# Hierarchical MoE block: three statically placed experts with 64-row tiles instead of two with 128 rows, with matching load order, slot rotation, scatter indices and overflow capacities

A Trainium2 kernel in Tile, reviewed for correctness before it was run.

## The reference

~~~python
import jax, jax.numpy as jnp
from jax import lax
import numpy as np
D_MODEL = 1024
BATCH = 1
SEQ = 512
DEPTH = 1
CHUNK = 64
CONV_CH = D_MODEL
CONV_WIDTH = 31
SG_WIDTH = D_MODEL
SG_HEADS = 8
SG_HEAD_DIM = SG_WIDTH // SG_HEADS
SG_BLOCK = 128
N_GROUPS = 4
EXPERTS_PER_GROUP = 8
N_EXPERTS = N_GROUPS * EXPERTS_PER_GROUP
TOP_K = 2
D_EXPERT = D_MODEL // 2
EXPERT_BLOCK = 256
IN_COLS = 2 * CONV_CH + 2 * SG_WIDTH + 2 * D_MODEL
EPS = 1e-6
kernel_name = "hybrid_conformer_gmlp_hmoe_block"
def rms_norm(x, g):
    xf = x.astype(jnp.float32)
    y = xf * lax.rsqrt(jnp.mean(xf * xf, axis=-1, keepdims=True) + EPS)
    return (y * g.astype(jnp.float32)).astype(x.dtype)
def layer_norm(x, g, b):
    xf = x.astype(jnp.float32)
    mu = jnp.mean(xf, axis=-1, keepdims=True)
    var = jnp.mean(jnp.square(xf - mu), axis=-1, keepdims=True)
    y = (xf - mu) * lax.rsqrt(var + EPS)
    return (y * g.astype(jnp.float32) + b.astype(jnp.float32)).astype(x.dtype)
def conformer_conv_branch(a, conv_w, conv_b, ln_g, ln_b, w_o, b_o):
    a1, a2 = jnp.split(a, 2, axis=-1)
    a = a1 * jax.nn.sigmoid(a2)
    kern = conv_w[:, None, :]
    y = lax.conv_general_dilated(
        a, kern, window_strides=(1,), padding=[(CONV_WIDTH - 1, 0)],
        dimension_numbers=("NWC", "WIO", "NWC"), feature_group_count=CONV_CH) + conv_b
    y = jax.nn.silu(layer_norm(y, ln_g, ln_b))
    return y @ w_o + b_o
def spatial_gating_branch(z, ln_g, ln_b, w_s, b_s, w_o, b_o):
    z = jax.nn.gelu(z, approximate=False)
    u, v = jnp.split(z, 2, axis=-1)
    v = layer_norm(v, ln_g, ln_b)
    bsz, seq, _ = v.shape
    n_blk = seq // SG_BLOCK
    v = v.reshape(bsz, n_blk, SG_BLOCK, SG_HEADS, SG_HEAD_DIM)
    blk = np.arange(SG_BLOCK) // CHUNK
    mask = jnp.asarray(blk[:, None] >= blk[None, :])
    w = w_s * mask[None].astype(w_s.dtype)
    sv = jnp.einsum("hqk,bnkhc->bnqhc", w, v) + b_s.T[:, :, None]
    s = u * sv.reshape(bsz, seq, SG_WIDTH)
    return s @ w_o + b_o
def hierarchical_moe(h, w_rg, b_rg, w_re, b_re, w_gate, w_up, w_down):
    bsz, seq, d = h.shape
    n_tok = bsz * seq
    xt = h.reshape(n_tok, d)
    g_logits = (xt @ w_rg + b_rg).astype(jnp.float32)
    g_prob = jax.nn.softmax(g_logits, axis=-1)
    g_sel = jnp.argmax(g_logits, axis=-1)
    g_w = jnp.take_along_axis(g_prob, g_sel[:, None], axis=-1)
    e_logits = (xt @ w_re + b_re).astype(jnp.float32).reshape(n_tok, N_GROUPS, EXPERTS_PER_GROUP)
    e_logits = jnp.take_along_axis(e_logits, g_sel[:, None, None], axis=1)[:, 0]
    top_v, top_i = lax.top_k(e_logits, TOP_K)
    e_w = jax.nn.softmax(top_v, axis=-1) * g_w
    expert_id = g_sel[:, None] * EXPERTS_PER_GROUP + top_i
    n_assign = n_tok * TOP_K
    flat_e = expert_id.reshape(-1)
    order = jnp.argsort(flat_e)
    sorted_e = flat_e[order]
    sorted_tok = order // TOP_K
    sorted_w = e_w.reshape(-1)[order]
    counts = jnp.bincount(flat_e, length=N_EXPERTS)
    starts = jnp.cumsum(counts) - counts
    padded = ((counts + EXPERT_BLOCK - 1) // EXPERT_BLOCK) * EXPERT_BLOCK
    pad_ends = jnp.cumsum(padded)
    pad_starts = pad_ends - padded
    dest = pad_starts[sorted_e] + jnp.arange(n_assign) - starts[sorted_e]
    n_blocks = -(-n_assign // EXPERT_BLOCK) + N_EXPERTS
    cap = n_blocks * EXPERT_BLOCK
    x_pad = jnp.zeros((cap, d), h.dtype).at[dest].set(xt[sorted_tok])
    block_e = jnp.minimum(
        jnp.searchsorted(pad_ends, jnp.arange(n_blocks) * EXPERT_BLOCK, side="right"), N_EXPERTS - 1)
    def run_block(args):
        xb, e = args
        return (jax.nn.silu(xb @ w_gate[e]) * (xb @ w_up[e])) @ w_down[e]
    y_pad = lax.map(run_block, (x_pad.reshape(n_blocks, EXPERT_BLOCK, d), block_e)).reshape(cap, d)
    y = y_pad[dest] * sorted_w[:, None].astype(h.dtype)
    out = jnp.zeros((n_tok, d), h.dtype).at[sorted_tok].add(y)
    return out.reshape(bsz, seq, d)
def setup_inputs(seed: int = 0) -> dict:
    key = jax.random.key(seed)
    ks = jax.random.split(key, 28)
    L, D = DEPTH, D_MODEL
    nrm = lambda k, shape, s: jax.random.normal(k, shape, jnp.float32) * s
    return {
        "x": nrm(ks[0], (BATCH, SEQ, D), 1.0),
        "norm_mix_g": 1.0 + nrm(ks[1], (L, D), 0.02),
        "w_in": nrm(ks[2], (L, D, IN_COLS), D ** -0.5),
        "b_in": nrm(ks[3], (L, IN_COLS), 0.02),
        "conv_w": nrm(ks[4], (L, CONV_WIDTH, CONV_CH), CONV_WIDTH ** -0.5),
        "conv_b": nrm(ks[5], (L, CONV_CH), 0.02),
        "conv_ln_g": 1.0 + nrm(ks[6], (L, CONV_CH), 0.02),
        "conv_ln_b": nrm(ks[7], (L, CONV_CH), 0.02),
        "w_conv_out": nrm(ks[8], (L, CONV_CH, D), CONV_CH ** -0.5),
        "b_conv_out": nrm(ks[9], (L, D), 0.02),
        "sg_ln_g": 1.0 + nrm(ks[10], (L, SG_WIDTH), 0.02),
        "sg_ln_b": nrm(ks[11], (L, SG_WIDTH), 0.02),
        "w_sg": nrm(ks[12], (L, SG_HEADS, SG_BLOCK, SG_BLOCK), SG_BLOCK ** -0.5),
        "b_sg": 1.0 + nrm(ks[13], (L, SG_HEADS, SG_BLOCK), 0.02),
        "w_sg_out": nrm(ks[14], (L, SG_WIDTH, D), SG_WIDTH ** -0.5),
        "b_sg_out": nrm(ks[15], (L, D), 0.02),
        "w_out": nrm(ks[16], (L, D, D), D ** -0.5),
        "b_out": nrm(ks[17], (L, D), 0.02),
        "norm_ffn_g": 1.0 + nrm(ks[18], (L, D), 0.02),
        "w_router_group": nrm(ks[19], (L, D, N_GROUPS), D ** -0.5),
        "b_router_group": nrm(ks[20], (L, N_GROUPS), 0.01),
        "w_router_expert": nrm(ks[21], (L, D, N_EXPERTS), D ** -0.5),
        "b_router_expert": nrm(ks[22], (L, N_EXPERTS), 0.01),
        "w_expert_gate": nrm(ks[23], (L, N_EXPERTS, D, D_EXPERT), D ** -0.5),
        "w_expert_up": nrm(ks[24], (L, N_EXPERTS, D, D_EXPERT), D ** -0.5),
        "w_expert_down": nrm(ks[25], (L, N_EXPERTS, D_EXPERT, D), D_EXPERT ** -0.5),
        "norm_final_g": 1.0 + nrm(ks[26], (D,), 0.02),
    }
def reference(x, norm_mix_g, w_in, b_in, conv_w, conv_b, conv_ln_g, conv_ln_b, w_conv_out, b_conv_out,
              sg_ln_g, sg_ln_b, w_sg, b_sg, w_sg_out, b_sg_out, w_out, b_out, norm_ffn_g,
              w_router_group, b_router_group, w_router_expert, b_router_expert,
              w_expert_gate, w_expert_up, w_expert_down, norm_final_g):
    for l in range(DEPTH):
        h = rms_norm(x, norm_mix_g[l])
        proj = h @ w_in[l] + b_in[l]
        a, z, gate_logits = jnp.split(proj, [2 * CONV_CH, 2 * CONV_CH + 2 * SG_WIDTH], axis=-1)
        y_a = conformer_conv_branch(a, conv_w[l], conv_b[l], conv_ln_g[l], conv_ln_b[l],
                                    w_conv_out[l], b_conv_out[l])
        y_b = spatial_gating_branch(z, sg_ln_g[l], sg_ln_b[l], w_sg[l], b_sg[l],
                                    w_sg_out[l], b_sg_out[l])
        g_a, g_b = jnp.split(jax.nn.sigmoid(gate_logits), 2, axis=-1)
        x = x + (g_a * y_a + g_b * y_b) @ w_out[l] + b_out[l]
        h = rms_norm(x, norm_ffn_g[l])
        x = x + hierarchical_moe(h, w_router_group[l], b_router_group[l], w_router_expert[l],
                                 b_router_expert[l], w_expert_gate[l], w_expert_up[l], w_expert_down[l])
    return rms_norm(x, norm_final_g)
_drawn_inputs = setup_inputs
def setup_inputs(seed=0):
    import zlib
    import numpy as np
    out = dict(_drawn_inputs(seed))
    spreads = {}
    factors = {'conv_ln_g': 17.69,
     'conv_ln_b': 19.413,
     'b_conv_out': 13.057,
     'sg_ln_g': 23.862,
     'sg_ln_b': 22.137,
     'b_sg': 21.276,
     'b_router_group': 34.952,
     'b_router_expert': 23.284,
     'norm_final_g': 7.834,
     'conv_b': 2.85,
     'b_sg_out': 8.0,
     'b_out': 7.282,
     'norm_ffn_g': 6.158}
    for name, (base, spread) in spreads.items():
        noise = np.random.default_rng([zlib.crc32(name.encode()), seed]).standard_normal(out[name].shape)
        drawn = base * np.exp(spread * noise) if base else spread * noise
        out[name] = __import__('jax').numpy.asarray(drawn.astype(out[name].dtype))
    for name, factor in factors.items():
        out[name] = (out[name] * factor).astype(out[name].dtype)
    return out
~~~

## The kernel before

This version passed the check below.

Parts that the change does not touch are left out, as marked.

~~~python
from contextlib import ExitStack
import numpy as np
import concourse.bass as bass
import concourse.tile as tile
from concourse import mybir
F32 = mybir.dt.float32
FR = mybir.dt.float32r
I32 = mybir.dt.int32
F16 = mybir.dt.float16
AF = mybir.ActivationFunctionType
ALU = mybir.AluOpType
AX = mybir.AxisListType
PSUM = bass.MemoryType.PSUM
DRAM = bass.MemoryType.DRAM
T, D, NB, KT, H, CW = 512, 1024, 4, 8, 8, 31
NE, NG, EPG, DE = 32, 4, 8, 512
NCH = 36
NS, NBIG, DEEP, NLATE, LATE_AT = 2, 8, 2, 3, -16
NOV, NMID = 14, 18
ORDER = "tsb" * 6 + "t" * 8 + "s" * 4
PJ = (2, 4, 6)
DJ = [j for j in range(8) if j not in PJ]
CN = 96 + CW * len(DJ) + 32 * len(PJ)
EPS = 1e-6
PAD = CW - 1
BIG = 1.0e30
(V_BA1, V_BA2, V_BU, V_BGB, V_BGA, V_BCO, V_BSO, V_CB, V_CG, V_CBB, V_SG, V_SB) = range(12)
R_GM, R_BV, R_GF, R_BO, R_GN, R_BS, R_BR = (0, 1024, 2048, 3072, 4096, 5120, 6144)
ROWS = 6144 + 36
def pack(x, norm_mix_g, w_in, b_in, conv_w, conv_b, conv_ln_g, conv_ln_b, w_conv_out, b_conv_out,
# ... lines 31 to 36 left out
    def proj(w):
        return w[0].reshape(KT, 128, 8, 128).transpose(2, 1, 0, 3)
    def chunk(t0, t1):
        return np.concatenate([t0, t1], axis=2).reshape(128, 2048)
    wco, wso = proj(a["w_conv_out"]), proj(a["w_sg_out"])
    ch = [chunk(win[0, j], win[1, j]) for j in range(8)]
    tok = lambda w: [w.reshape(KT, 128, D)[kh * 4:kh * 4 + 4, :, c * 512:c * 512 + 512].transpose(1, 0, 2).reshape(128, 2048)
                     for c in range(2) for kh in range(2)]
    ch += tok(a["w_in"][0][:, 3 * D:4 * D])
# ... lines 46 to 51 left out
    bi = a["b_in"][0].reshape(6, 8, 128)
    vec = lambda n: a[n][0].reshape(8, 128)
    vs = [bi[0], bi[1], bi[2], bi[5], bi[4], vec("b_conv_out"), vec("b_sg_out"), vec("conv_b"),
          vec("conv_ln_g"), vec("conv_ln_b"), vec("sg_ln_g"), vec("sg_ln_b")]
# ... lines 56 to 70 left out
def body(tc, nc, d, out, dbg=None):
    es = ExitStack()
    pe, act, dve, pool, sp = nc.tensor, nc.scalar, nc.vector, nc.gpsimd, nc.sync
    dbg = dbg or {}
    x, wmix, cst, rows, wsg, wexp = (d[k] for k in ("x", "wmix", "cst", "rows", "wsg", "wexp"))
    def mk(name, bufs=1, **k):
        return es.enter_context(tc.tile_pool(name=name, bufs=bufs, **k))
    keep = mk("keep")
    mp, mq = ExitStack(), ExitStack()
    big = mq.enter_context(tc.tile_pool(name="big", bufs=6))
    wsp = mq.enter_context(tc.tile_pool(name="wsp", bufs=3))
    stg = mq.enter_context(tc.tile_pool(name="stg", bufs=2))
    tmp = mp.enter_context(tc.tile_pool(name="tmp", bufs=2, side="right"))
    ddr = mk("ddr", space=DRAM)
    es.enter_context(tc.manual_schedule())
    h2d = ddr.tile([T, D], F32, name="h2d")
    yd = ddr.tile([2 * T, D], F32, name="yd")
    yo = ddr.tile([2 * T, D], F32, name="yo")
    ident = keep.tile([128, 128], F32, name="ident")
    cs = keep.tile([128, CN + KT * 36], F32, name="cs")
    eps = keep.tile([128, 1], F32, name="eps")
    vec = lambda v, j: cs[:, v * 8 + j:v * 8 + j + 1]
    cw = lambda j, t: cs[:, 96 + DJ.index(j) * CW + t:96 + DJ.index(j) * CW + t + 1]
    wr = cs[:, CN:].rearrange("p (k c) -> p k c", k=KT)
    cpw = cs[:, CN - 32 * len(PJ):CN].rearrange("p (j q) -> p j q", q=32)
    def rowb(c0, n):
        return bass.AP(tensor=rows.tensor, offset=rows.offset + c0, ap=[[0, 128], [1, n]])
    def rsqrt(dst, v, tmp, scale=1.0):
        act.activation(dst, v, AF.Sqrt, bias=eps, scale=scale)
# ... lines 100 to 108 left out
    def acc():
        return ps.tile([128, 512], F32, name="acc", tag="acc")
    def aux():
        return ps2.tile([128, 512], F32, name="aux", tag="aux")
    F, HI, LO = {}, {}, {}
    def stage(i):
        if i < NCH:
            F[i] = stg.tile([128, 2048], F32, name=f"f{i}", tag="f")
            sp.dma_start(F[i], wmix[i])
    def split_into(i, src, np_, he=None):
        hl = wsp.tile([128, 2, 2048], FR, name=f"hl{i}", tag="hl")
# ... lines 120 to 132 left out
        if np_:
            pool.tensor_tensor(LO[i][:, n:], src[:, n:], h[:, n:], ALU.subtract)
    def split(i, np_=1024, he=None):
        if i < NCH:
            split_into(i, F[i], np_, he)
    def w3(i):
        r = lambda t: t.rearrange("p (k c) -> p k c", k=4 if 8 <= i < 12 or i >= 32 else KT)
        return r(HI[i]), r(LO[i])
    xs = big.tile([128, NB, D], F32, name="xs", tag="st")
    gr = tmp.tile([1, D], F32, name="gr", tag="wg", bufs=1)
# ... lines 143 to 151 left out
    vali = keep.tile([128, 8], F32, name="vali")
    slot = keep.tile([128, 128], F32, name="slot")
    i8 = keep.tile([128, NOV], F32, name="i8")
    for t_, pat, base, mul in ((vali, [[128, 8]], 1, 1), (slot, [[1, 128]], 0, 0), (i8, [[1, NOV]], 0, 0)):
        pool.iota(t_, pattern=pat, base=base, channel_multiplier=mul, allow_small_or_imprecise_dtypes=True)
    dve.tensor_scalar(ident, slot, 1.0, vali[:, 0:1], ALU.add, ALU.is_equal)
    desc = keep.tile([128, NE], F32, name="desc")
    pool.iota(desc, pattern=[[-1, NE]], base=NE, channel_multiplier=0, allow_small_or_imprecise_dtypes=True)
    dve.tensor_scalar(desc, desc, 1.0 / 64, None, ALU.mult)
    kre, kce, hf01 = (keep.tile([128, n], F32, name=q) for q, n in (("kre", NE), ("kce", 2), ("hf01", 1)))
    dve.tensor_copy(kre, desc)
    dve.tensor_scalar(kre[:, :NS], desc[:, :NS], 4096.0, None, ALU.add)
    dve.tensor_scalar(kce[:, 0:1], vali[:, 0:1], -1.0 / 64, (NE + 1) / 64.0, ALU.mult, ALU.add)
    dve.tensor_scalar(kce[:, 1:2], vali[:, 0:1], NS + 0.5, 4096.0, ALU.is_le, ALU.mult)
    dve.tensor_tensor(kce[:, 0:1], kce[:, 0:1], kce[:, 1:2], ALU.add)
    dve.tensor_scalar(hf01, vali[:, 0:1], 64.5, None, ALU.is_ge)
    ones = keep.tile([128, 128], F32, name="ones")
    pool.memset(ones, 1.0)
    capr = keep.tile([128, NE], F32, name="capr")
    pool.memset(capr[:, :NBIG], 128.0)
    pool.memset(capr[:, NBIG:NMID], 64.0)
    pool.memset(capr[:, NMID:], 32.0)
    qt4 = keep.tile([128, 1], F32, name="qt4")
    dve.tensor_scalar(qt4, vali[:, 0:1], 32.5, None, ALU.is_ge)
    for q in (64.5, 96.5):
        dve.scalar_tensor_tensor(qt4, vali[:, 0:1], q, qt4, ALU.is_ge, ALU.add)
    gp = [aux(), aux()]
    for hf in range(2):
        pe.matmul(gp[hf], ones[:1], gr[:, hf * 512:hf * 512 + 512], start=True, stop=True)
    sel = keep.tile([128, 32], F32, name="sel")
# ... lines 182 to 184 left out
    tri16 = keep.tile([128, 128], F16, name="tri16")
    ones16 = keep.tile([128, 128], F16, name="ones16")
    ecol = keep.tile([NE, 128], F16, name="ecol")
    dve.tensor_scalar(ecol, slot[:NE], 0.0, vali[:NE, 0:1], ALU.mult, ALU.add)
    dve.tensor_scalar(tri16, slot, 1.0, vali[:, 0:1], ALU.add, ALU.is_gt)
    pool.memset(ones16, 1.0)
    st = tmp.tile([128, 3 * NB + 1], F32, name="st1", tag="st1", bufs=1)
    act.activation(st[:, 3 * NB:], eps, AF.Sqrt)
    def pair(name, dt=FR):
        return [big.tile([128, KT, T], dt, name=f"{name}{q}", tag="st") for q in range(2)]
# ... lines 195 to 199 left out
    def head_a(b):
        sq = tmp.tile([128, D], F32, name="sq", tag="bv", bufs=1)
# ... lines 202 to 222 left out
    head_s(1)
    head_b(0, lambda: split(0, 1024, ((act, 0, 640), (dve, 640, 1408), (pool, 1408, 2048))))
    head_b(1)
    head_a(2)
# ... lines 227 to 230 left out
    SC = {}
    brb = keep.tile([128, 36], F32, name="brb")
    gfp = keep.tile([128, 8], F32, name="gfp")
    def spatial_load():
# ... lines 235 to 237 left out
        SC["wg"] = tmp.tile([128, H, 128], F32, name="wg", tag="wg", bufs=1)
        sp.dma_start(SC["wg"], wsg.rearrange("p (h q) -> p h q", h=H))
        pool.memset(SC["wg"][64:128, :, 0:64], 0.0)
        SC["bv"] = tmp.tile([128, D], F32, name="bv", tag="bv", bufs=1)
        sp.dma_start(SC["bv"], rowb(R_BV, D))
        SC["TT"] = tmp.tile([128, H, 128], F32, name="TT", tag="TT", bufs=1)
# ... lines 244 to 256 left out
    def run_bg(n):
        for _ in range(n):
            live = [q for q in bg if q]
            if not live:
                return
            i = BI[0] % min(len(live), 2)
            live[i].pop(0)()
            BI[0] += 1
    CT = {}
    def conv_load(j):
        ct = big.tile([128, 4096], F32, name=f"ct{j}", tag="st")
        xv = ct[:, :4 * 540].rearrange("p (g u) -> p g u", g=4)
        wv = ct[:, 4 * 540:4 * 540 + 1024].rearrange("p (q c) -> p q c", c=32)
        CT[j] = xv, wv
        pool.memset(xv[:, :, :32], 0.0)
        pool.tensor_tensor(wv, sel.unsqueeze(1).to_broadcast([128, 32, 32]),
                           cpw[:, PJ.index(j)].unsqueeze(2).to_broadcast([128, 32, 32]), ALU.mult)
    def conv_shift(j):
# ... lines 275 to 303 left out
    def mm_tok(p, hi, lo, mv, b, kh):
        n = 0
        bs = slice(b * 128, (b + 1) * 128)
        for k in range(4):
            for w, m in ((hi, 0), (lo, 0), (hi, 1)):
# ... lines 309 to 313 left out
    def unit_a(i):
# ... lines 315 to 317 left out
        if i == 0:
            def part(b, n, w, m):
                bs = slice(b * 256, (b + 1) * 256)
                for p, c in ((p1, 0), (p2, 128)):
                    for k in range(KT):
# ... lines 323 to 342 left out
        sg = tmp.tile([128, T], F32, name="sg", tag="sg")
# ... lines 344 to 350 left out
        if i == 3:
            z = tmp.tile([128, DE], F32, name="z", tag="s1")
# ... lines 353 to 356 left out
    V = keep.tile([128, NB, D], F32, name="V", tag="X")
    vst = tmp.tile([128, NB, 2, 6], F32, name="vst", tag="vst", bufs=1)
    vmv = tmp.tile([128, NB, 2], F32, name="vmv", tag="vmv", bufs=1)
    vrs = tmp.tile([128, 2, NB], F32, name="vrs", tag="vrs", bufs=1)
    VP = {}
# ... lines 362 to 389 left out
    S = {}
    UU = {}
    def unit_u(i):
# ... lines 393 to 396 left out
        for q in range(2):
# ... lines 398 to 402 left out
            u = tmp.tile([128, T], F32, name="u", tag="sg")
# ... lines 404 to 406 left out
    def unit_s(i):
        for q in range(2):
# ... lines 409 to 413 left out
            s1 = tmp.tile([128, NB, 128], F32, name="s1", tag="s1")
# ... lines 415 to 420 left out
    SG = {}
    def unit_g(i, vb):
        hi, lo = w3(i)
        pre(i)
        for q in range(2):
# ... lines 426 to 431 left out
            SG[j] = tmp.tile([128, T], F32, name="sgt", tag="sgt")
            act.activation(SG[j], p, AF.Sigmoid, bias=vec(vb, j))
    def unit_yb(i):
# ... lines 435 to 438 left out
        if i == 17:
            S["mB"] = keep.tile([128, KT, T], F32, name="mB", tag="X")
# ... lines 441 to 446 left out
    def unit_ya(i):
        hi, lo = w3(i)
        pre(i)
        if i == 25:
            S["m"] = [[t[:, q] for q in range(2)] for t in
                      (big.tile([128, 2, KT, T // 2], FR, name=f"mT{g}", tag="st") for g in range(2))]
        for q in range(2):
# ... lines 454 to 456 left out
            m = tmp.tile([128, T], F32, name="m", tag="s1")
# ... lines 458 to 461 left out
    def colsum(src):
# ... lines 463 to 466 left out
        q = tmp.tile([128, T], F32, name="cs", tag="s1")
# ... lines 468 to 483 left out
    def conv_ln_z():
        p = colsum2(S["q"])
        r = tmp.tile([128, 2, T], F32, name="crs", tag="bv", bufs=1)
# ... lines 487 to 517 left out
    m1 = es.enter_context(tc.tile_pool(name="m1", bufs=1, side="right", reuse_waits="tile"))
    X2 = keep.tile([128, NB, D], F32, name="X2", tag="X")
    rbo = m1.tile([128, D], F32, name="rbo", tag="rbo")
# ... lines 521 to 524 left out
    for c in range(4):
        cs_ = slice(c * 256, c * 256 + 256)
        pool.tensor_tensor(X2[:, :, cs_], X2[:, :, cs_], rbo[:, cs_].unsqueeze(1).to_broadcast([128, NB, 256]), ALU.add)
    scr = m1.tile([128, D], F32, name="scr", tag="rbo")
    cused = [0]
    def kt_(shape, name, dt=F32):
        n = int(np.prod(shape)) * (1 if dt == F16 else 2)
        c = cused[0]
        if c + n > 2 * CN:
            return keep.tile([128] + shape, dt, name=name)
# ... lines 535 to 539 left out
    def bc(t, n):
        return t.unsqueeze(len(t.shape)).to_broadcast(list(t.shape) + [n])
    ss, sr, LG = kt_([NB, 2], "ss"), kt_([3, NB], "sr"), kt_([NB, 36], "LG")
    gmx, V8, rk = kt_([NB], "gmx"), kt_([NB, 8], "V8"), kt_([8], "rk")
    A = kt_([2, NB, NE], "A", F16)
    S16 = kt_([NB, NE], "S16", F16)
    P16 = kt_([NB, NE], "P16", F16)
    dve.memset(P16[:, 0], 0.0)
    lgp, tab = acc(), acc()
    tabT = tab[:NE, 128:256]
    h2 = {}
    first = {}
# ... lines 552 to 562 left out
    def out_tr(c, b):
# ... lines 564 to 566 left out
        xTs[c, b] = xT = m1.tile([128, 512], F32, name="x2T", tag=("xh", "xl")[(b + c) % 2])
# ... lines 568 to 579 left out
    def route_norm(b):
        bs = slice(b, b + 1)
        dve.tensor_reduce(sr[:, 0, bs], ss[:, b], AX.X, ALU.add)
        rsqrt(sr[:, 1, bs], sr[:, 0, bs], sr[:, 2, bs], 1.0 / D)
    def route_sel(b):
        bs = slice(b, b + 1)
        t, ov, oh = scratch(b)
        lg = LG[:, b]
# ... lines 588 to 619 left out
    def route_tab(b):
        t, ov, oh = scratch(b)
        for j in range(2):
            pe.matmul(tab[:, :NS], oh[:, j], ov[:, j, :NS], start=b + j == 0, stop=b + j == NB, skip_group_check=True)
            pe.matmul(tabT, ov[:, j], oh[:, j], start=False, stop=b + j == NB, skip_group_check=True)
    def h2_out(b):
        h2[b] = m1.tile([128, D], F32, name=f"h2{b}", tag="ysb", bufs=2)
        act.activation(h2[b], X2[:, b], AF.Copy, scale=sr[:, 1, b:b + 1])
        pool.dma_start(h2d[b * 128:(b + 1) * 128], h2[b])
    steps = [(0, kh, b) for kh in range(2) for b in range(NB)] + [(1, kh, b) for b in range(NB) for kh in range(2)]
    split(34, 1024)
    for n, (c, kh, b) in enumerate(steps):
        out_mm(c, kh, b)
        if n == NB - 1:
            split(35, 1024)
        done = lambda lag, cs_: n >= lag and steps[n - lag][1] and steps[n - lag][0] in cs_
        for lag, f in ((1, out_tr), (2, out_logits)):
            if done(lag, (0, 1)):
                f(steps[n - lag][0], steps[n - lag][2])
        for lag, f in ((1, route_norm), (2, h2_out), (2, route_sel), (4, route_rank), (5, route_tab)):
            if done(lag, (1,)):
                f(steps[n - lag][2])
    mq.close()
    m2 = es.enter_context(tc.tile_pool(name="m2", bufs=1, reuse_waits="tile"))
    cap = [128] * NS + [min(128 if r < NBIG else 64 if r < NMID else 32, 2 * T // (r - NS + 1)) for r in range(NS, NE)]
    order, left = list(range(NS)), {"b": list(range(NS, NBIG)), "s": list(range(NBIG, NMID)), "t": list(range(NMID, NE))}
    for c in ORDER:
        order.append(left[c].pop(0))
    rows_ = lambda r: 128 if r < NBIG else 64 if r < NMID else 32
    loads = [(0, 0), (0, 1), (1, 0), (1, 1), (0, 2), (1, 2), (2, 0), (2, 1)]
    for n in range(3, NE):
        loads += [(n, 0), (n, 1), (n - 1, 2)]
    loads = loads[:-3] + [(NE - 2, 2), ("Y", 0), ("Y", 1)] + [(NE - 1, q) for q in range(3)]
    loads.insert(LATE_AT, ("late", 0))
    SLOTS = (1, 3, 4, 5, 8, 0, 6, 7, 2)
    NSLOT = len(SLOTS)
    W, EV, nld = {}, {}, [0]
    rot, tag_of = [SLOTS[k] for k in (0, 1, 2, 3, 4, 6, 7, 5, 8)], {}
    def wtile(k, t=None):
        if t is None:
            t = rot.pop(0)
            if k >= len(loads) or loads[k][0] != "late":
                rot.append(t)
        tag_of[k] = f"w{t}"
        return m2.tile([128, 4096], F32, name=f"w{k}", tag=f"w{t}")
    lay = sorted(range(NSLOT), key=lambda k: SLOTS[k])
    W0 = {k: wtile(k, SLOTS[k]) for k in lay if SLOTS[k] < 7}
    XG = [m2.tile([128, D], F32, name=f"xg{q}", tag=f"xg{q}") for q in range(2)]
    pads = [m2.tile([128, DE], F32, name=f"pad{q}", tag=q) for q in ("sg", "h")]
    for q in ("hh", "hl"):
        m2.tile([128, DE], F32, name=f"room{q}", tag=q)
    W0.update({k: wtile(k, SLOTS[k]) for k in lay if SLOTS[k] >= 7})
    inflight, scattered = [], []
    after = mybir.DependencyInfo(mybir.DependencyClass.Sync, mybir.DependencyReason.DATA)
    def throttle(ins):
        inflight.append(ins)
        if len(inflight) > DEEP:
            tc.add_manual_dep(ins.ins, inflight[-1 - DEEP].ins.name, after, reason="loads in turn")
    def piece():
        k = nld[0]
        if k >= len(loads) or (loads[k][0] == "Y" and not scattered):
            return
        nld[0] += 1
        n, q = loads[k]
        W[n, q] = W0.pop(k) if k in W0 else wtile(k)
        if n == "late":
            late()
            return
        if n == "Y":
            Y = W[n, q].rearrange("p (b c) -> p b c", b=NB)
            sp.dma_start(Y, yd[q * T:q * T + T].rearrange("(b p) c -> p b c", p=128))
            return
        r = order[n]
        if r < NS:
            throttle(sp.dma_start(W[n, q], wexp[r, q]))
            return
# ... lines 696 to 698 left out
        parts = {(NE - 1, 0): 2, (NE - 1, 1): 4, (NE - 1, 2): 4}.get((n, q), 1)
        v = lambda t: t.rearrange("p (h k) -> p h k", h=1 if q == 2 else 2)
        step = 4096 // parts // (1 if q == 2 else 2)
        for z in range(parts):
            zs = slice(z * step, (z + 1) * step)
            src = wexp[bass.ds(EV[r], 1), q].rearrange("o p (h k) -> p (o h) k", h=1 if q == 2 else 2)
            ins = sp.dma_start(v(W[n, q])[:, :, zs], src[:, :, zs])
            if z == 0:
                throttle(ins)
    for _ in range(3 * NS):
        piece()
    out_tr(1, NB - 1)
# ... lines 711 to 716 left out
    for q in range(2):
        pool.memset(XG[q], 0.0)
    route_sel(NB - 1)
    route_rank(NB - 1)
    route_tab(NB - 1)
    fill = [0, 0]
    def sm(shape):
        n = int(np.prod(shape))
        q = 0 if fill[0] + n <= DE else 1
        v = pads[q][:, fill[q]:fill[q] + n]
        fill[q] += n
        if len(shape) > 1:
            names = "abcd"[:len(shape)]
            v = v.rearrange(f"p ({' '.join(names)}) -> p {' '.join(names)}", **dict(zip(names, shape)))
        return v
    def slots(p, n, gi_, si_):
        tb = sm([3, n])
        dve.tensor_scalar(tb[:, 0], p, 0.0, 8192.0, ALU.is_equal, ALU.mult)
        dve.scalar_tensor_tensor(tb[:, 1], p, -1.0, tb[:, 0], ALU.add, ALU.add)
        dve.tensor_scalar(tb[:, 2], tb[:, 1], float(T), -float(T), ALU.is_ge, ALU.mult)
        dve.tensor_tensor(gi_, tb[:, 1], tb[:, 2], ALU.add)
        if si_ is not None:
            dve.tensor_copy(si_, tb[:, 1])
        return tb[:, 1]
    gi, si = kt_([NE], "gi", I32), kt_([NE], "si", I32)
    eid = kt_([NE], "eid", I32)
    def gather(n):
        if n >= NE:
            return
        r = order[n]
        m = cap[r]
        pool.indirect_dma_start(out=XG[n % len(XG)][:m], out_offset=None, in_=h2d,
                                in_offset=bass.IndirectOffsetOnAxis(ap=gi[:m, r:r + 1], axis=0),
                                bounds_check=T - 1, oob_is_err=False)
    slots(tab[:, :NS], NS, gi[:, :NS], si[:, :NS])
    gather(0)
    gather(1)
    pc = acc()
    pe.matmul(pc[:, :NE], ones16, P16[:, NB - 1], start=True, stop=False)
    pe.matmul(pc[:, :NE], ones16, S16[:, NB - 1], start=False, stop=True)
    pe.matmul(pc[:NE, 64:65], P16[:, NB - 1], ones16[:, :1], start=False, stop=False, skip_group_check=True)
    pe.matmul(pc[:NE, 64:65], S16[:, NB - 1], ones16[:, :1], start=False, stop=True, skip_group_check=True)
    krow, kcol, kr, cnt = sm([NE]), sm([1]), kt_([1], "kr"), sm([1])
    dve.tensor_tensor(krow, pc[:, :NE], kre, ALU.add)
    dve.tensor_tensor(kcol[:NE], pc[:NE, 64:65], kce[:NE, 0:1], ALU.add)
    kg = sm([NE])
    dve.scalar_tensor_tensor(kg[:NE], krow[:NE], kcol[:NE], ones[:NE, :NE], ALU.is_gt, ALU.mult, accum_out=kr[:NE])
    Pm = sm([NE // 2]).bitcast(F16)[:NE]
    dve.tensor_scalar(Pm, slot[:NE, :NE], kr[:NE], None, ALU.is_equal)
    pq = acc()
    pe.matmul(pq[:, :NE], ecol, Pm, start=True, stop=True)
    dve.tensor_scalar(eid, pq[:, :NE], -1.0, None, ALU.add)
    tT = sm([3, 64]).rearrange("p a b -> p (a b)").bitcast(F16).rearrange("p (q s) -> p q s", q=3)[:NE]
    act.activation(tT[:, 0], tabT, AF.Copy)
    for q in (2, 4):
        dve.tensor_copy(tT[:, q // 2].rearrange("p (a b) -> p a b", a=q),
                        tabT[:, :128 // q].unsqueeze(1).to_broadcast([NE, q, 128 // q]))
    pt = acc()
    pe.matmul(pt[:, :NBIG], tT[:, 0], Pm[:, :NBIG], start=True, stop=True)
    pe.matmul(pt[:, NBIG:NMID], tT[:, 1], Pm[:, NBIG:NMID], start=True, stop=True)
    pe.matmul(pt[:, NMID:NE], tT[:, 2], Pm[:, NMID:], start=True, stop=True)
    cc = sm([64]).bitcast(F16)[:NE]
    tb1 = slots(pt[:, NS:NE], NE - NS, gi[:, NS:], None)
    dve.tensor_copy(si[:, NS:NBIG], tb1[:, :NBIG - NS])
    dve.tensor_scalar(si[:, NBIG:NMID], tb1[:, NBIG - NS:NMID - NS], 2.0, hf01, ALU.mult, ALU.add)
    dve.tensor_scalar(si[:, NMID:], tb1[:, NMID - NS:], 4.0, qt4, ALU.mult, ALU.add)
    XG += [m1.tile([128, D], F32, name=f"xg{2 + q}", tag=t) for q, t in enumerate(("gfb", "rbo"))]
    for q in (2, 3):
        pool.memset(XG[q], 0.0)
        gather(q)
    E, XT = {}, {}
    def x_tr(n):
        if n >= NE:
            return
        m = rows_(order[n])
        xg = XG[n % len(XG)]
        XT[n] = xT = m1.tile([128, KT, m], F32, name="xT", tag=("xh", "xl")[n % 2])
        nb = max(1, m * KT // 512)
        kb = KT // nb
        for hf in range(nb):
            p = aux()
            for k in range(kb):
                kk = hf * kb + k
                pe.transpose(p[:, k * m:(k + 1) * m], xg[:m, kk * 128:(kk + 1) * 128], ident[:m, :m])
            pv = p[:, :kb * m].rearrange("p (k t) -> p k t", k=kb)
            ks = slice(hf * kb, hf * kb + kb)
            dve.tensor_tensor(xT[:, ks], pv, bc(gfp[:, ks], m), ALU.mult)
        gather(n + len(XG))
    def up(n, c):
        small, tiny = order[n] >= NBIG, order[n] >= NMID
        if c == 0:
            E[n] = {}
            p = E[n]["p"] = acc()
            E[n]["g"], E[n]["u"] = (p[64:128, :256 if tiny else DE], p[:64, :256 if tiny else DE]) if small else (p, acc())
        w = W[n, c].rearrange("p (q k f) -> p q k f", q=2, k=4)
        for kk in range(4):
            kt = c * 4 + kk
            if tiny:
                for i in range(4):
                    f = i % 2 * 256
# ... lines 817 to 822 left out
    def glu(n):
        m = max(64, rows_(order[n]))
        fw = 256 if order[n] >= NMID else DE
        s_ = m2.tile([128, DE], F32, name="sg", tag="sg")[:m, :fw]
        act.activation(s_, E[n]["g"], AF.Silu)
        E[n]["h"] = h = m2.tile([128, DE], F32, name="h", tag="h")[:m, :fw]
# ... lines 829 to 832 left out
    def h_tr(n):
        m = max(64, rows_(order[n]))
        nk = 2 if order[n] >= NMID else 4
        p = acc()
        for k in range(nk):
            pe.transpose(p[:, k * m:(k + 1) * m], E[n]["h"][:, k * 128:(k + 1) * 128], ident[:m, :m])
        hh = m2.tile([128, nk, m], F32, name="hh", tag="hh")
# ... lines 840 to 849 left out
    def down_tiny(n):
        r = order[n]
        w = W[n, 2].rearrange("p (k f) -> p k f", k=4)
        p = acc()
        for kt in range(4):
            f = kt // 2 * 32
            for i in range(4):
                pe.matmul(p[i * 32:i * 32 + 32, :256], E[n]["hT"][:, kt % 2, f:f + 32], w[:, kt, i * 256:i * 256 + 256],
                          start=kt == 0, stop=kt == 3, skip_group_check=True)
        ysb = m1.tile([128, 256], F32, name="ysb", tag="ysb", bufs=2)
        act.activation(ysb, p[:, :256], AF.Copy)
        pool.indirect_dma_start(out=ydq, out_offset=bass.IndirectOffsetOnAxis(ap=si[:, r:r + 1], axis=0),
                                in_=ysb, in_offset=None, bounds_check=8 * T - 1, oob_is_err=False)
    def down(n):
        small = order[n] >= NBIG
        if order[n] >= NMID:
            down_tiny(n)
            return
        p = acc()
        y = [p[:64], p[64:]] if small else [p, acc()]
        if n >= NE - NLATE:
            late_down(n, y)
            return
        down_mm(n, y)
        ysb = m1.tile([128, 512 if small else D], F32, name="ysb", tag="ysb", bufs=2)
        if small:
            act.activation(ysb, p, AF.Copy)
        else:
            act.activation(ysb[:, :512], y[0], AF.Copy)
            dve.tensor_copy(ysb[:, 512:], y[1])
        r = order[n]
        m = 64 + cap[r] if small else cap[r]
        pool.indirect_dma_start(out=ydh if small else yd,
                                out_offset=bass.IndirectOffsetOnAxis(ap=si[:m, r:r + 1], axis=0),
                                in_=ysb[:m], in_offset=None, bounds_check=(4 if small else 2) * T - 1, oob_is_err=False)
    wt, fs = kt_([4, NB], "wt"), kt_([3, NB], "fs")
    ge, gs = kt_([NB, NG], "ge"), kt_([NB], "gs")
    LT = {"ws": kt_([1], "ws")}
    f1, same = kt_([3], "f1"), m2.tile([128, 128], F32, name="same", tag="hl")
    sv, so = kt_([2, 2], "sv"), kt_([1], "so", I32)
    mx, over = kt_([1], "mx"), kt_([1], "over", I32)
    def route_rest():
        for q in range(NLATE):
            r, h = order[NE - NLATE + q] - NS, (slice(0, 64), slice(64, 128), slice(0, 128))[q]
            dve.tensor_copy(sv[h, q // 2, 0:1], tb1[h, r:r + 1])
        dve.tensor_scalar(sv[:, :, 1], sv[:, :, 0], -float(T), None, ALU.add)
        dve.tensor_scalar(so, gi[:, order[-1]:order[-1] + 1], 2.0, hf01, ALU.mult, ALU.add)
        dve.tensor_copy(cnt[:NE], pc[:NE, 64:65])
        dve.tensor_scalar(cc, slot[:NE], 0.0, cnt[:NE], ALU.mult, ALU.add)
        pe.matmul(pq[:, NE:2 * NE], cc, Pm, start=True, stop=True)
        dve.tensor_tensor(krow, pq[:, NE:2 * NE], capr, ALU.subtract)
        dve.tensor_reduce(mx, krow, AX.X, ALU.max)
        dve.tensor_scalar(over, mx, 0.0, None, ALU.is_gt)
# ... lines 903 to 914 left out
    def late():
# ... lines 916 to 921 left out
        LT["o1"], LT["ot"] = LT["wr"][:, 1], LT["wr"][:, 0, :256].rearrange("p (b s) -> p b s", b=NB)
        pool.iota(LT["io"], pattern=[[1, T]], base=0, channel_multiplier=0, allow_small_or_imprecise_dtypes=True)
    def late_rows(j):
        p = aux()
# ... lines 926 to 945 left out
    def late_down(n, y):
        if n == NE - NLATE:
            LT["c"] = m1.tile([128, 2, DE], F32, name="yc", tag="ysb", bufs=2)
        else:
            y = y[::-1]
        down_mm(n, y)
        h = slice(0, 64) if n == NE - NLATE else slice(64, 128)
        act.activation(LT["c"][h, 0], y[0], AF.Copy)
        act.activation(LT["c"][h, 1], y[1], AF.Copy)
# ... lines 955 to 967 left out
    def finish_b(O, bs):
        for b in bs:
            dve.scalar_tensor_tensor(O[:, b], X2[:, b], fs[:, 1, b:b + 1], LT["gnb"], ALU.mult, ALU.mult)
            sp.dma_start(out[b * 128:(b + 1) * 128], O[:, b])
    for _ in range(NSLOT - 3 * NS):
        piece()
    x_tr(0)
    route_rest()
    for n in range(NE - 1):
# ... lines 977 to 981 left out
        if n:
            down(n - 1)
            piece()
        if n == NE - NLATE:
            scattered.append(True)
        h_tr(n)
        if n in (NE - 7, NE - 6):
            late_rows(n - NE + 7)
        if n in (NE - 5, NE - 4):
            late_oh(n - NE + 5)
    while nld[0] < len(loads):
        piece()
    Y = [W["Y", j] for j in range(2)]
    O = wtile(nld[0]).rearrange("p (b c) -> p b c", b=NB)
# ... lines 996 to 1001 left out
    act.activation(f1[:, 0:1], eps, AF.Sqrt)
    pool.tensor_tensor(X2[:, 3], X2[:, 3], y3, ALU.add)
    for b in (0, 1, 3, 2):
        if b < 3:
# ... lines 1006 to 1028 left out
    o31 = m1.tile([128, DE], F32, name="o31", tag="ysb", bufs=2)
# ... lines 1030 to 1033 left out
    dve.scalar_tensor_tensor(o31, p, f1[:, 1:2], LT["tm"], ALU.mult, ALU.mult)
    pool.indirect_dma_start(out=out.rearrange("t (h c) -> (t h) c", h=2),
                            out_offset=bass.IndirectOffsetOnAxis(ap=so, axis=0), in_=o31, in_offset=None,
                            bounds_check=2 * T - 1, oob_is_err=False)
    def overflow():
        p = acc()
        down_mm(NE - 1, [p[:64], p[64:]])
        y1 = m1.tile([128, DE], F32, name="y1", tag="ysb", bufs=2)
        dve.tensor_copy(y1, p)
        for b in range(NB):
            late_add([LT["o1"][:64], LT["o1"][64:]], [y1[:64], y1[64:]], b)
        kept = [tag_of[loads.index(q)] for q in (("late", 0), (NE - 1, 2))]
        free = [f"w{t}" for t in SLOTS if f"w{t}" not in kept]
        z = m2.tile([128, DE], F32, name="z", tag=free[0])
        pool.memset(z, 0.0)
        zero_rows(yo, z)
        fill[:] = [0, 0]
        pads[:] = [m2.tile([128, DE], F32, name=f"opad{q}", tag=q) for q in ("sg", "h")]
        pn = acc()
        for b in range(NB):
            pe.matmul(pn[:NE, :128], S16[:, b], ones16, start=b == 0, stop=b == NB - 1)
        n16 = m2.tile([128, 2, 128], F16, name="n16", tag="hl")
        nv = n16[:NE, 0]
        ce, cd, ov = sm([1])[:NE], sm([NE // 2]).bitcast(F16)[:NE], sm([128])[:NE]
        dve.tensor_scalar(ce, kr[:NE], NBIG - 0.5, 64.0, ALU.is_lt, ALU.mult)
        t1 = sm([1])[:NE]
        dve.tensor_scalar(t1, kr[:NE], NMID - 0.5, 32.0, ALU.is_lt, ALU.mult)
        dve.tensor_tensor(ce, ce, t1, ALU.add)
        dve.tensor_scalar(ce, ce, 32.0, None, ALU.add)
        dve.tensor_scalar(cd, ident[:NE, :NE], ce, None, ALU.mult)
        dve.tensor_scalar(ov, pn[:NE, :128], ce, None, ALU.subtract)
        dve.tensor_scalar(nv, ov, 0.0, None, ALU.is_gt)
        for c in (128.0, 256.0, 384.0):
            dve.scalar_tensor_tensor(nv, ov, c, nv, ALU.is_gt, ALU.add)
        pb = acc()
        pe.matmul(pb[:, :NE + 1], nv, tri16[:NE, :NE + 1], start=True, stop=True)
        pe.matmul(pb[:, 64:64 + NE], ones16[:NE], cd, start=True, stop=True)
        base, capb = sm([NE + 1]), sm([NE])
# ... lines 1072 to 1075 left out
        pa = m1.tile([128, NOV, NE], F32, name="pa", tag="xh")
# ... lines 1077 to 1089 left out
        oh2 = m1.tile([128, 8, 128], F16, name="oh2", tag="xl")
        dve.tensor_tensor(oh2, slot.unsqueeze(1).to_broadcast([128, 8, 128]), bc(rm, 128), ALU.is_equal)
        ov2 = n16[:, 1, :8 * NOV].rearrange("p (q i) -> p q i", q=8)
        o2 = sm([8, NOV])
        dve.tensor_tensor(o2, i8.unsqueeze(1).to_broadcast([128, 8, NOV]), bc(ob, NOV), ALU.is_equal)
        dve.tensor_tensor(ov2, o2, bc(vali, NOV), ALU.mult)
        p2 = acc()
        for q in range(8):
            pe.matmul(p2[:, :NOV], oh2[:, q], ov2[:, q], start=q == 0, stop=q == 7)
        gi2, si2 = kt_([NOV], "gi2", I32), kt_([NOV], "si2", I32)
        slots(p2[:, :NOV], NOV, gi2, si2)
        ei = sm([NOV])
        dve.tensor_tensor(pa, base[:, 1:].unsqueeze(1).to_broadcast([128, NOV, NE]), bc(i8, NE), ALU.is_le)
        dve.tensor_reduce(ei, pa, AX.X, ALU.add)
        dve.tensor_scalar(ei, ei, float(NE - 1), None, ALU.min)
        wi, wf, p1 = kt_([3, NOV], "wi", I32), sm([NOV]), sm([1])
        dve.tensor_scalar(p1, vali[:, 0:1], -1.0, None, ALU.add)
        for q in range(3):
# ... lines 1108 to 1110 left out
        NR = NE * 384
        def wload(t, q, i):
            pool.indirect_dma_start(out=t, out_offset=None, in_=wrows,
                                    in_offset=bass.IndirectOffsetOnAxis(ap=wi[:, q, i:i + 1], axis=0),
                                    bounds_check=NR - 1, oob_is_err=False)
        for i in range(NOV):
            wp = [m2.tile([128, 4096], F32, name=f"wo{q}", tag=free[3 * (i % 2) + q]) for q in range(3)]
            for q in range(3):
                wload(wp[q], q, i)
            xg = XG[i % 2]
            pool.indirect_dma_start(out=xg, out_offset=None, in_=h2d,
                                    in_offset=bass.IndirectOffsetOnAxis(ap=gi2[:, i:i + 1], axis=0),
                                    bounds_check=T - 1, oob_is_err=False)
            xT = m1.tile([128, KT, 128], F32, name="xTo", tag="xh")
            for hf in range(2):
                p = aux()
                for k in range(4):
                    kk = hf * 4 + k
                    pe.transpose(p[:, k * 128:(k + 1) * 128], xg[:, kk * 128:(kk + 1) * 128], ident)
                ks = slice(hf * 4, hf * 4 + 4)
                dve.tensor_tensor(xT[:, ks], p.rearrange("p (k t) -> p k t", k=4), bc(gfp[:, ks], 128), ALU.mult)
            pg = [acc(), acc()]
# ... lines 1133 to 1136 left out
            h = m2.tile([128, DE], F32, name="ho", tag="h")
# ... lines 1138 to 1142 left out
            hT_ = m2.tile([128, 4, 128], F32, name="hTo", tag="hl")
            dve.tensor_copy(hT_.rearrange("p k t -> p (k t)"), p)
            ysb = m1.tile([128, D], F32, name="yso", tag="ysb", bufs=2)
            wv = wp[2].rearrange("p (k f) -> p k f", k=4)
            for hf in range(2):
# ... lines 1148 to 1150 left out
                act.activation(ysb[:, hf * 512:hf * 512 + 512], y, AF.Copy)
            pool.indirect_dma_start(out=yo, out_offset=bass.IndirectOffsetOnAxis(ap=si2[:, i:i + 1], axis=0),
                                    in_=ysb, in_offset=None, bounds_check=2 * T - 1, oob_is_err=False)
        Yo = [m2.tile([128, 4096], F32, name=f"yo{j}", tag=free[j]) for j in range(2)]
        Oo = m2.tile([128, 4096], F32, name="oo", tag=free[2]).rearrange("p (b c) -> p b c", b=NB)
        gno = m2.tile([128, D], F32, name="gno", tag=free[3])
# ... lines 1157 to 1171 left out
def kernel(**inputs):
# ... lines 1173 to 1176 left out
    d = {k: nc.dram_tensor(f"in_{k}", v.shape, mybir.dt.from_np(v.dtype), kind="ExternalInput").ap()
         for k, v in arrays.items()}
    out = nc.dram_tensor("out", [T, D], F32, kind="ExternalOutput").ap()
# ... lines 1180 to 1184 left out
~~~

## The change

The change starts the expert phase with three experts whose weights load before routing is known, instead of two, and runs each in the packed 64-row form already used for middle-ranked experts. All nine weight slots can then be filled early with static loads. The scatter indices of the static experts now come from the duplicated 64-slot table, because a 64-row expert writes two half rows per token. Capacities, load order, slot rotation, late-expert lookups and the overflow path are adjusted to match.

~~~diff
--- before.py
+++ after.py
@@ -14,11 +14,11 @@
 DRAM = bass.MemoryType.DRAM
 T, D, NB, KT, H, CW = 512, 1024, 4, 8, 8, 31
 NE, NG, EPG, DE = 32, 4, 8, 512
 NCH = 36
-NS, NBIG, DEEP, NLATE, LATE_AT = 2, 8, 2, 3, -16
-NOV, NMID = 14, 18
-ORDER = "tsb" * 6 + "t" * 8 + "s" * 4
+NS, NBIG, DEEP, NLATE, LATE_AT = 3, 8, 2, 3, -16
+NOV, NMID = 15, 18
+ORDER = "tsb" * 5 + "t" * 9 + "s" * 5
 PJ = (2, 4, 6)
 DJ = [j for j in range(8) if j not in PJ]
 CN = 96 + CW * len(DJ) + 32 * len(PJ)
 EPS = 1e-6
@@ -167,9 +167,10 @@
     dve.tensor_scalar(hf01, vali[:, 0:1], 64.5, None, ALU.is_ge)
     ones = keep.tile([128, 128], F32, name="ones")
     pool.memset(ones, 1.0)
     capr = keep.tile([128, NE], F32, name="capr")
-    pool.memset(capr[:, :NBIG], 128.0)
+    pool.memset(capr[:, :NS], 64.0)
+    pool.memset(capr[:, NS:NBIG], 128.0)
     pool.memset(capr[:, NBIG:NMID], 64.0)
     pool.memset(capr[:, NMID:], 32.0)
     qt4 = keep.tile([128, 1], F32, name="qt4")
     dve.tensor_scalar(qt4, vali[:, 0:1], 32.5, None, ALU.is_ge)
@@ -640,22 +641,22 @@
             if done(lag, (1,)):
                 f(steps[n - lag][2])
     mq.close()
     m2 = es.enter_context(tc.tile_pool(name="m2", bufs=1, reuse_waits="tile"))
-    cap = [128] * NS + [min(128 if r < NBIG else 64 if r < NMID else 32, 2 * T // (r - NS + 1)) for r in range(NS, NE)]
+    cap = [64] * NS + [min(128 if r < NBIG else 64 if r < NMID else 32, 2 * T // (r - NS + 1)) for r in range(NS, NE)]
     order, left = list(range(NS)), {"b": list(range(NS, NBIG)), "s": list(range(NBIG, NMID)), "t": list(range(NMID, NE))}
     for c in ORDER:
         order.append(left[c].pop(0))
-    rows_ = lambda r: 128 if r < NBIG else 64 if r < NMID else 32
-    loads = [(0, 0), (0, 1), (1, 0), (1, 1), (0, 2), (1, 2), (2, 0), (2, 1)]
-    for n in range(3, NE):
+    rows_ = lambda r: 64 if r < NS else 128 if r < NBIG else 64 if r < NMID else 32
+    loads = [(0, 0), (0, 1), (1, 0), (1, 1), (0, 2), (2, 0), (2, 1), (1, 2), (2, 2), (3, 0), (3, 1)]
+    for n in range(4, NE):
         loads += [(n, 0), (n, 1), (n - 1, 2)]
     loads = loads[:-3] + [(NE - 2, 2), ("Y", 0), ("Y", 1)] + [(NE - 1, q) for q in range(3)]
     loads.insert(LATE_AT, ("late", 0))
     SLOTS = (1, 3, 4, 5, 8, 0, 6, 7, 2)
     NSLOT = len(SLOTS)
     W, EV, nld = {}, {}, [0]
-    rot, tag_of = [SLOTS[k] for k in (0, 1, 2, 3, 4, 6, 7, 5, 8)], {}
+    rot, tag_of = list(SLOTS), {}
     def wtile(k, t=None):
         if t is None:
             t = rot.pop(0)
             if k >= len(loads) or loads[k][0] != "late":
@@ -728,14 +729,14 @@
         if len(shape) > 1:
             names = "abcd"[:len(shape)]
             v = v.rearrange(f"p ({' '.join(names)}) -> p {' '.join(names)}", **dict(zip(names, shape)))
         return v
-    def slots(p, n, gi_, si_):
+    def slots(p, n, gi_, si_, o=0):
         tb = sm([3, n])
         dve.tensor_scalar(tb[:, 0], p, 0.0, 8192.0, ALU.is_equal, ALU.mult)
         dve.scalar_tensor_tensor(tb[:, 1], p, -1.0, tb[:, 0], ALU.add, ALU.add)
         dve.tensor_scalar(tb[:, 2], tb[:, 1], float(T), -float(T), ALU.is_ge, ALU.mult)
-        dve.tensor_tensor(gi_, tb[:, 1], tb[:, 2], ALU.add)
+        dve.tensor_tensor(gi_, tb[:, 1, o:], tb[:, 2, o:], ALU.add)
         if si_ is not None:
             dve.tensor_copy(si_, tb[:, 1])
         return tb[:, 1]
     gi, si = kt_([NE], "gi", I32), kt_([NE], "si", I32)
@@ -747,9 +748,9 @@
         m = cap[r]
         pool.indirect_dma_start(out=XG[n % len(XG)][:m], out_offset=None, in_=h2d,
                                 in_offset=bass.IndirectOffsetOnAxis(ap=gi[:m, r:r + 1], axis=0),
                                 bounds_check=T - 1, oob_is_err=False)
-    slots(tab[:, :NS], NS, gi[:, :NS], si[:, :NS])
+    slots(tab[:, :NS], NS, gi[:, :NS], None)
     gather(0)
     gather(1)
     pc = acc()
     pe.matmul(pc[:, :NE], ones16, P16[:, NB - 1], start=True, stop=False)
@@ -771,16 +772,17 @@
     for q in (2, 4):
         dve.tensor_copy(tT[:, q // 2].rearrange("p (a b) -> p a b", a=q),
                         tabT[:, :128 // q].unsqueeze(1).to_broadcast([NE, q, 128 // q]))
     pt = acc()
-    pe.matmul(pt[:, :NBIG], tT[:, 0], Pm[:, :NBIG], start=True, stop=True)
+    pe.matmul(pt[:, NS:NBIG], tT[:, 0], Pm[:, NS:NBIG], start=True, stop=True)
+    pe.matmul(pt[:, :NS], tT[:, 1], Pm[:, :NS], start=True, stop=True)
     pe.matmul(pt[:, NBIG:NMID], tT[:, 1], Pm[:, NBIG:NMID], start=True, stop=True)
     pe.matmul(pt[:, NMID:NE], tT[:, 2], Pm[:, NMID:], start=True, stop=True)
     cc = sm([64]).bitcast(F16)[:NE]
-    tb1 = slots(pt[:, NS:NE], NE - NS, gi[:, NS:], None)
-    dve.tensor_copy(si[:, NS:NBIG], tb1[:, :NBIG - NS])
-    dve.tensor_scalar(si[:, NBIG:NMID], tb1[:, NBIG - NS:NMID - NS], 2.0, hf01, ALU.mult, ALU.add)
-    dve.tensor_scalar(si[:, NMID:], tb1[:, NMID - NS:], 4.0, qt4, ALU.mult, ALU.add)
+    tb1 = slots(pt[:, :NE], NE, gi[:, NS:], None, NS)
+    dve.tensor_copy(si[:, NS:NBIG], tb1[:, NS:NBIG])
+    for c0, c1, mul, off in ((0, NS, 2.0, hf01), (NBIG, NMID, 2.0, hf01), (NMID, NE, 4.0, qt4)):
+        dve.tensor_scalar(si[:, c0:c1], tb1[:, c0:c1], mul, off, ALU.mult, ALU.add)
     XG += [m1.tile([128, D], F32, name=f"xg{2 + q}", tag=t) for q, t in enumerate(("gfb", "rbo"))]
     for q in (2, 3):
         pool.memset(XG[q], 0.0)
         gather(q)
@@ -802,9 +804,9 @@
             ks = slice(hf * kb, hf * kb + kb)
             dve.tensor_tensor(xT[:, ks], pv, bc(gfp[:, ks], m), ALU.mult)
         gather(n + len(XG))
     def up(n, c):
-        small, tiny = order[n] >= NBIG, order[n] >= NMID
+        small, tiny = rows_(order[n]) < 128, order[n] >= NMID
         if c == 0:
             E[n] = {}
             p = E[n]["p"] = acc()
             E[n]["g"], E[n]["u"] = (p[64:128, :256 if tiny else DE], p[:64, :256 if tiny else DE]) if small else (p, acc())
@@ -860,9 +862,9 @@
         act.activation(ysb, p[:, :256], AF.Copy)
         pool.indirect_dma_start(out=ydq, out_offset=bass.IndirectOffsetOnAxis(ap=si[:, r:r + 1], axis=0),
                                 in_=ysb, in_offset=None, bounds_check=8 * T - 1, oob_is_err=False)
     def down(n):
-        small = order[n] >= NBIG
+        small = rows_(order[n]) < 128
         if order[n] >= NMID:
             down_tiny(n)
             return
         p = acc()
@@ -889,9 +891,9 @@
     sv, so = kt_([2, 2], "sv"), kt_([1], "so", I32)
     mx, over = kt_([1], "mx"), kt_([1], "over", I32)
     def route_rest():
         for q in range(NLATE):
-            r, h = order[NE - NLATE + q] - NS, (slice(0, 64), slice(64, 128), slice(0, 128))[q]
+            r, h = order[NE - NLATE + q], (slice(0, 64), slice(64, 128), slice(0, 128))[q]
             dve.tensor_copy(sv[h, q // 2, 0:1], tb1[h, r:r + 1])
         dve.tensor_scalar(sv[:, :, 1], sv[:, :, 0], -float(T), None, ALU.add)
         dve.tensor_scalar(so, gi[:, order[-1]:order[-1] + 1], 2.0, hf01, ALU.mult, ALU.add)
         dve.tensor_copy(cnt[:NE], pc[:NE, 64:65])
@@ -1058,8 +1060,10 @@
         dve.tensor_scalar(ce, kr[:NE], NBIG - 0.5, 64.0, ALU.is_lt, ALU.mult)
         t1 = sm([1])[:NE]
         dve.tensor_scalar(t1, kr[:NE], NMID - 0.5, 32.0, ALU.is_lt, ALU.mult)
         dve.tensor_tensor(ce, ce, t1, ALU.add)
+        dve.tensor_scalar(t1, kr[:NE], NS - 0.5, -64.0, ALU.is_lt, ALU.mult)
+        dve.tensor_tensor(ce, ce, t1, ALU.add)
         dve.tensor_scalar(ce, ce, 32.0, None, ALU.add)
         dve.tensor_scalar(cd, ident[:NE, :NE], ce, None, ALU.mult)
         dve.tensor_scalar(ov, pn[:NE, :128], ce, None, ALU.subtract)
         dve.tensor_scalar(nv, ov, 0.0, None, ALU.is_gt)
~~~

## The check

The check is the build for the chip, then a run in the instruction-level simulator with its race detector on. The run must end, and the outputs must be finite and agree with the reference within bounds. The ways it can end:

A. it passes
B. a data race: two accesses to the same memory (SBUF, PSUM or DRAM) that nothing orders, a PSUM bank conflict among them
C. a semaphore race: a wait that different increments can meet, or an increment or clear that is not ordered with a wait and can change what the wait sees
D. deadlock or hang: instructions wait on each other for ever, whether the build finds the cycle, the simulator stops, or the run times out
E. NaN or inf turns up in an output or on the way
F. wrong values: finite, but they differ from the reference by more than the check allows
G. a read of memory that was never written or still holds another tile's data, or an access out of bounds
H. the build refuses the kernel: no space, an operand or instruction that the hardware rules do not allow, or a check of the builder such as low-precision accumulation
I. the chip stops the program with an error

## The review, before the run

**Static experts: gather, weights and scatter (least trust).** For n = 0..2, `order[n]` is r = n.
- Weights come from `wexp[r, q]`, so r is an expert number.
- Gather indices come from `slots(tab[:, :NS], NS, gi[:, :NS], None)`. Column e of `tab` is expert e, so r is again an expert number.
- Scatter indices now come from `tb1 = slots(pt[:, :NE], ...)`, with `si[:, 0:NS]` made from `tb1[:, 0:NS]`. `pt[:, :NS]` is `tT[:, 1]` times `Pm[:, :NS]`, and `Pm` is `slot == kr`, so its column r is the expert of **rank** r.

Rank and number agree only if experts 0, 1, 2 rank in that order. `kre[:, :NS]` is `desc + 4096` and `kce` gets the same 4096 for p < 3. `krow` is then count + 4096 + (32 − e)/64. The bonus puts the three in ranks 0..2, but among them the integer count decides, and `desc` only breaks ties.

With counts 20, 45, 30, expert 1 gets rank 0, expert 2 rank 1 and expert 0 rank 2. `down(0)` computes expert 0 on expert 0's tokens and scatters with expert 1's list.

The old code took both `gi` and `si` for these columns from `tab`, and skipped `pt[:, :NS]` by slicing `pt[:, NS:NE]`. The order inside the static set had no consumer before. An identity selector was needed here. Only non-increasing counts escape, about one chance in six.

The damage is finite. The three lists are permuted but all used, so their `yd` rows are still written. Padding rows of `XG` are zero and give zero outputs. Roughly 96 of 1024 assignments would hold another token's result, well beyond rounding.

**Weight slots.** The nine static loads fill the nine slots, and `NSLOT - 3 * NS` is 0. The loop appears to issue two pieces before `down(n - 1)` and one after it.
- With `rot = list(SLOTS)`, (3,0) and (3,1) follow expert 0, (4,0) and (4,1) follow expert 1, (3,2) follows (0,2), (5,0) and (5,1) follow expert 2, and (4,2) follows (1,2).
- (6,0) then takes the slot of (2,2) in trip 3, before `down(2)` is written. The load must wait for that read.
- `down(2)` needs no later SP load, so per-engine order has no cycle. A strictly global order would block here at the build. From trip 4 the rotation lines up again.

**Counts.** `ORDER` has 14 t, 10 s and 5 b, which is 29 = 32 − 3. The last three are s, as `late_down` requires.

**Scratch.** The visible `sm` use before the loop is 9 + 34 + 32 + 16 + 192 + 64 + 96 = 443 of 512 columns. In overflow, `ov2` needs 8·15 = 120 of 128. `pa` is 480 floats, within its tag.

**PSUM.** `pt` gets four single-matmul groups on disjoint columns. Each `start=True` clears bits, not data, as the PSUM page of the Trainium skill says, and nothing accumulates later. `tab[:, :3]` stays clear of `tabT` at column 128.

**Shapes.** `small` now follows `rows_` in `up` and `down`. `m = 64 + cap[r]` is 128, and `ydh` with bound 4T − 1 fits the half rows. Empty slots give 8191·2, out of bounds and skipped.

**Indices.** `route_rest` uses `order[...]` without `- NS`, matching the full-width `tb1`. The `o=NS` offset fills `gi[:, NS:]` with 29 columns.

**Overflow.** `capr` gives 64 to ranks 0..2. `ce` is 64 + 32 − 64 + 32 = 64 there. Both agree with `cap`, and equal caps make the order within the set harmless.

**Races.** Ordering on `gi`, `si`, `XG` and the weight tiles is generated from tile accesses. No new unordered access was found.

Chances: A 0.16, B 0.03, C 0.01, D 0.09, E 0.02, F 0.60, G 0.04, H 0.04, I 0.01

Forecast: F

## The result

The version gave wrong values.

~~~text
output 0 (1, 512, 1024): relative error 2.313e-01 (under 2e-2 is asked for); farthest at (0, 478, 238): -18.74527931213379 for 25.46084976196289
~~~

## The repair

A later version passed the same check. Against the failing version:

~~~diff
--- before.py
+++ after.py
@@ -154,22 +154,22 @@
     i8 = keep.tile([128, NOV], F32, name="i8")
     for t_, pat, base, mul in ((vali, [[128, 8]], 1, 1), (slot, [[1, 128]], 0, 0), (i8, [[1, NOV]], 0, 0)):
         pool.iota(t_, pattern=pat, base=base, channel_multiplier=mul, allow_small_or_imprecise_dtypes=True)
     dve.tensor_scalar(ident, slot, 1.0, vali[:, 0:1], ALU.add, ALU.is_equal)
     desc = keep.tile([128, NE], F32, name="desc")
     pool.iota(desc, pattern=[[-1, NE]], base=NE, channel_multiplier=0, allow_small_or_imprecise_dtypes=True)
     dve.tensor_scalar(desc, desc, 1.0 / 64, None, ALU.mult)
     kre, kce, hf01 = (keep.tile([128, n], F32, name=q) for q, n in (("kre", NE), ("kce", 2), ("hf01", 1)))
     dve.tensor_copy(kre, desc)
-    dve.tensor_scalar(kre[:, :NS], desc[:, :NS], 4096.0, None, ALU.add)
+    dve.tensor_scalar(kre[:, :NS], desc[:, :NS], 65536.0, None, ALU.mult)
     dve.tensor_scalar(kce[:, 0:1], vali[:, 0:1], -1.0 / 64, (NE + 1) / 64.0, ALU.mult, ALU.add)
-    dve.tensor_scalar(kce[:, 1:2], vali[:, 0:1], NS + 0.5, 4096.0, ALU.is_le, ALU.mult)
-    dve.tensor_tensor(kce[:, 0:1], kce[:, 0:1], kce[:, 1:2], ALU.add)
+    dve.tensor_scalar(kce[:, 1:2], vali[:, 0:1], NS + 0.5, 65535.0, ALU.is_le, ALU.mult)
+    dve.scalar_tensor_tensor(kce[:, 0:1], kce[:, 0:1], kce[:, 1:2], kce[:, 0:1], ALU.mult, ALU.add)
     dve.tensor_scalar(hf01, vali[:, 0:1], 64.5, None, ALU.is_ge)
     ones = keep.tile([128, 128], F32, name="ones")
     pool.memset(ones, 1.0)
     capr = keep.tile([128, NE], F32, name="capr")
     pool.memset(capr[:, :NS], 64.0)
     pool.memset(capr[:, NS:NBIG], 128.0)
     pool.memset(capr[:, NBIG:NMID], 64.0)
     pool.memset(capr[:, NMID:], 32.0)
     qt4 = keep.tile([128, 1], F32, name="qt4")
@@ -649,21 +649,23 @@
     rows_ = lambda r: 64 if r < NS else 128 if r < NBIG else 64 if r < NMID else 32
     loads = [(0, 0), (0, 1), (1, 0), (1, 1), (0, 2), (2, 0), (2, 1), (1, 2), (2, 2), (3, 0), (3, 1)]
     for n in range(4, NE):
         loads += [(n, 0), (n, 1), (n - 1, 2)]
     loads = loads[:-3] + [(NE - 2, 2), ("Y", 0), ("Y", 1)] + [(NE - 1, q) for q in range(3)]
     loads.insert(LATE_AT, ("late", 0))
     SLOTS = (1, 3, 4, 5, 8, 0, 6, 7, 2)
     NSLOT = len(SLOTS)
     W, EV, nld = {}, {}, [0]
-    rot, tag_of = list(SLOTS), {}
+    rot, tag_of = list(SLOTS[:-1]), {}
     def wtile(k, t=None):
         if t is None:
+            if k == NSLOT + 10:
+                rot.insert(0, SLOTS[-1])
             t = rot.pop(0)
             if k >= len(loads) or loads[k][0] != "late":
                 rot.append(t)
         tag_of[k] = f"w{t}"
         return m2.tile([128, 4096], F32, name=f"w{k}", tag=f"w{t}")
     lay = sorted(range(NSLOT), key=lambda k: SLOTS[k])
     W0 = {k: wtile(k, SLOTS[k]) for k in lay if SLOTS[k] < 7}
     XG = [m2.tile([128, D], F32, name=f"xg{q}", tag=f"xg{q}") for q in range(2)]
     pads = [m2.tile([128, DE], F32, name=f"pad{q}", tag=q) for q in ("sg", "h")]
~~~

## Which parts matter

Each of these was run through the same check:

- only the part of the repair at lines 163 to 166 (from `dve.tensor_scalar(kre[:, :NS], desc[:, :NS], 4096.0, None, ALU.add)`) of the failing version: passed the check
- only the part of the repair at lines 658 to 661 (from `rot, tag_of = list(SLOTS), {}`) of the failing version: gave wrong values, as before

## Why

**The fault.** For the three static experts, three things must refer to the same expert: weights, gather list and scatter list. Weights come from `throttle(sp.dma_start(W[n, q], wexp[r, q]))`, where r is an expert number. The gather list comes from `slots(tab[:, :NS], NS, gi[:, :NS], None)`, whose columns are also expert numbers.

The scatter list changed source. It now goes through `pe.matmul(pt[:, :NS], tT[:, 1], Pm[:, :NS], start=True, stop=True)` and `tb1` into `si[:, 0:NS]`. `Pm` is `slot == kr`, so column r selects the expert of **rank** r.

**Why rank differs from number.** `kr` counts how many row keys exceed an expert's own key. In the failing version the keys of experts 0 to 2 are count + 4096 + (32 − e)/64. The 4096 keeps the three ahead of the rest, because a count is at most 512: 512 tokens, two different experts each. Among the three the integer count decides, and the 1/64 steps only break ties. Unless their counts are non-increasing, at least two lists change places. `down(n)` then writes one expert's results into the `ydh` half rows of another expert's assignments. These are valid rows and finite numbers, which fits a relative error of 2.313e-01 with no other complaint.

The version before drew both `gi` and `si` for these columns from `tab`, and used the ranked table only from `NS` up. The order inside the static set therefore did no harm there.

**The repair.** The lines at 163 to 166 remove the fault; alone they pass the check.
- `kre[:, :NS]` becomes `desc` × 65536, which is (32 − e)·1024: 32768, 31744 and 30720.
- `kce` becomes v·65535 + v with v = (32 − p)/64 for the first three partitions, the same three values, exact in fp32. Elsewhere the factor is 0 and v stays.

The fixed parts of neighbouring keys now differ by 1024, more than any count that is added to them. Ranks 0, 1, 2 are experts 0, 1, 2 for every input, and all other keys stay far below 30720. This is a cure: it makes true what the scatter table assumes.

The change to `rot` and `wtile` has nothing to do with the fault. Alone it gave wrong values as before, and the other part passes without it. It changes which load takes the slot of (2,2): index 17, which is (6,0), in the failing version; index 19, which is (5,2), in the repair. Any effect on time is not shown.

**Not settled.** The actual counts of the three experts are not shown, nor is the permutation that occurred. Token 478 is not tied to a particular expert by anything printed. Whether the overflow path ran is also not shown.

## On a chip

Yes, by the code: the indices in `si` are computed wrongly, so the indirect scatter would write one expert's results into another's valid rows on a chip as well. It is plain arithmetic in the kernel and not an objection of the checker; no chip run is shown.

## The review in hindsight

The review named the cause and the letter. What decided it was asking, for each index table, whether its column was an expert number or a rank: "Rank and number agree only if experts 0, 1, 2 rank in that order." It then worked the key with counts 20, 45, 30 and saw that 4096 fixes the set but not the order within it. It also explained why the earlier version was safe, although the key lines are untouched by the diff.

Its size estimates were looser. "Roughly 96 of 1024 assignments" takes average counts and a permutation that moves all three lists; a swap moves only two. "About one chance in six" takes all orders of the counts as equally likely. Neither figure carries the forecast.

The slot reuse by (6,0) was rightly treated as a wait and not as the fault. The run ended with values, the slot lines alone still gave wrong values, and the version with only the key lines repaired keeps this reuse and passes.

## What to carry to other kernels

When a change moves one index table to another source, write beside every table what its column number means, and check that gather, weights and scatter of one unit agree. A large enough common bonus in a sort key fixes which items come first, not their order among themselves. If that order must be fixed, its step has to exceed the largest difference that the added values can make. Unchanged lines deserve the same reading when a new consumer starts to rely on them.
